# A change to a kernel

A Trainium2 kernel in Tile. Each change is traced through the code before it is run; then its result is given, and at the end why.

## The inputs

From the reference program:

~~~python
D_MODEL = 2048
BATCH = 1
SEQ = 256
DEPTH = 1
HEAD_DIM = 128
SB_HEADS = 6
SB_BLOCK = 128
DIL_GROUPS = ((128, 1), (512, 4), (2048, 16))
DIL_HEADS_PER_GROUP = 2
DIL_HEADS = DIL_HEADS_PER_GROUP * len(DIL_GROUPS)
GLA_HEADS = 4
GLA_DK = 128
GLA_DV = 256
GLA_GATE_RANK = 16
GLA_GATE_TAU = 16.0
GLA_CHUNK = 64
N_BRANCH = 3
D_FF = -(-8 * D_MODEL // (3 * 256)) * 256
N_MOD = 6
EPS = 1e-6
SB_W = SB_HEADS * HEAD_DIM
DIL_W = DIL_HEADS * HEAD_DIM
DIL_OUT_W = DIL_HEADS_PER_GROUP * HEAD_DIM
GLA_QK_W = GLA_HEADS * GLA_DK
GLA_V_W = GLA_HEADS * GLA_DV
IN_SPLITS = (SB_W, SB_W, SB_W, DIL_W, DIL_W, DIL_W, GLA_QK_W, GLA_QK_W, GLA_V_W, GLA_V_W, GLA_GATE_RANK, N_BRANCH * D_MODEL)
IN_WIDTH = sum(IN_SPLITS)
kernel_name = "hybrid_sb_dilated_gla_adaln_block"
_drawn_inputs = setup_inputs
def setup_inputs(seed: int = 0) -> dict:
    key = jax.random.key(seed)
    ks = jax.random.split(key, 20)
    L, D = DEPTH, D_MODEL
    def normal(k, shape, scale):
        return jax.random.normal(k, shape, jnp.float32) * scale
    return {
        "x": normal(ks[0], (BATCH, SEQ, D), 1.0),
        "c": normal(ks[1], (BATCH, D), 1.0),
        "w_ada": normal(ks[2], (L, D, N_MOD * D), 0.5 * D ** -0.5),
        "b_ada": normal(ks[3], (L, N_MOD * D), 0.02),
        "norm1_gain": 1.0 + normal(ks[4], (L, D), 0.02),
        "norm2_gain": 1.0 + normal(ks[5], (L, D), 0.02),
        "w_in": normal(ks[6], (L, D, IN_WIDTH), D ** -0.5),
        "sb_q_gain": 1.0 + normal(ks[7], (L, HEAD_DIM), 0.02),
        "sb_k_gain": 1.0 + normal(ks[8], (L, HEAD_DIM), 0.02),
        "dil_q_gain": 1.0 + normal(ks[9], (L, HEAD_DIM), 0.02),
        "dil_k_gain": 1.0 + normal(ks[10], (L, HEAD_DIM), 0.02),
        "w_gla_a": normal(ks[11], (L, GLA_GATE_RANK, GLA_QK_W), GLA_GATE_RANK ** -0.5),
        "b_gla_a": normal(ks[12], (L, GLA_QK_W), 0.02),
        "gla_out_gain": 1.0 + normal(ks[13], (L, GLA_DV), 0.02),
        "w_br_sb": normal(ks[14], (L, SB_W, D), SB_W ** -0.5),
        "w_br_dil": normal(ks[15], (L, DIL_OUT_W, D), DIL_OUT_W ** -0.5),
        "w_br_gla": normal(ks[16], (L, GLA_V_W, D), GLA_V_W ** -0.5),
        "w_out": normal(ks[17], (L, D, D), D ** -0.5),
        "w_ffn_in": normal(ks[18], (L, D, 2 * D_FF), D ** -0.5),
        "w_ffn_out": normal(ks[19], (L, D_FF, D), D_FF ** -0.5),
    }
def setup_inputs(seed=0):
    import zlib
    import numpy as np
    out = dict(_drawn_inputs(seed))
    spreads = {}
    factors = {'norm1_gain': 8.0,
     'norm2_gain': 8.0,
     'sb_q_gain': 28.673,
     'sb_k_gain': 30.827,
     'dil_q_gain': 8.0,
     'dil_k_gain': 8.0,
     'w_gla_a': 2.965,
     'b_gla_a': 41.957,
     'gla_out_gain': 8.0}
    for name, (base, spread) in spreads.items():
        noise = np.random.default_rng([zlib.crc32(name.encode()), seed]).standard_normal(out[name].shape)
        drawn = base * np.exp(spread * noise) if base else spread * noise
        out[name] = __import__('jax').numpy.asarray(drawn.astype(out[name].dtype))
    for name, factor in factors.items():
        out[name] = (out[name] * factor).astype(out[name].dtype)
    return out
~~~

## The kernel

This version passes the check below. Parts that the changes do not touch are left out, as marked.

~~~python
from contextlib import ExitStack, contextmanager, nullcontext
import numpy as np
import concourse.bass as bass
import concourse.tile as tile
from concourse import mybir
from concourse.masks import make_identity
from concourse._compat import with_exitstack
F32 = mybir.dt.float32
F32R = mybir.dt.float32r
U8 = mybir.dt.uint8
AF = mybir.ActivationFunctionType
ALU = mybir.AluOpType
AX = mybir.AxisListType
P = 128
T = 256
NT = T // P
D = 2048
KC = D // P
DFF = 5632
NB = 512
# ... lines 21 to 27 left out
SEG_SHIFT1, SEG_SCALE1, SEG_GATE1, SEG_SHIFT2, SEG_SCALE2, SEG_GATE2 = range(6)
# ... lines 29 to 32 left out
AHEAD = 4000
WARM = (8, 2, 2, 2, 1, 2, 2, 4)
BADA = 58
RATE_FIRST = 0.8
BLOCKS_X, BLOCKS_Y, BLOCKS_Z = (1, 2, 3, 4), (5, 6, 7, 8), (9, 10, 11, 12, 0)
TWO = 3
VISITS = ((BLOCKS_X, 1, 4, 4, 5), (BLOCKS_Z, 1, 5, 5, 7), (BLOCKS_Y, 3, 7, 7, 9), (BLOCKS_X, 4, 9, 9, 11),
# ... lines 40 to 53 left out
RANK = 16
ROW_N1, ROW_N2, ROW_SBQ, ROW_SBK, ROW_DILQ, ROW_DILK, ROW_GB, ROW_GG = 16, 32, 48, 49, 50, 51, 52, 56
def shape_constants():
    i = np.arange(P)
    low = (i[:, None] > i[None, :]).astype(np.float32)
# ... lines 59 to 68 left out
    for lv in GLA_LEVELS:
        seg = (i[:, None] // (2 * lv)) == (i[None, :] // (2 * lv))
# ... lines 71 to 75 left out
def trunk(ctx: ExitStack, tc: tile.TileContext, I, out):
    nc = tc.nc
    const = ctx.enter_context(tc.tile_pool(name="const", bufs=1))
    slot = ctx.enter_context(tc.tile_pool(name="slot", bufs=1))
    wp = ctx.enter_context(tc.tile_pool(name="wp", bufs=4))
    sp = ctx.enter_context(tc.tile_pool(name="sp", bufs=3))
    away = ctx.enter_context(tc.tile_pool(name="away", bufs=1, space=bass.MemoryType.DRAM))
# ... lines 83 to 85 left out
    def nm(base):
        uid[0] += 1
        return f"{base}_{uid[0]}"
    def S(tag, shape, dtype=F32):
        return slot.tile(shape, dtype, tag=tag, name=nm(tag))
    def small(shape, dtype=F32, bufs=8):
        return sp.tile(shape, dtype, tag="tiny", name=nm("tiny"), bufs=bufs)
    def scr(shape, dtype=F32):
        return sp.tile(shape, dtype, tag="scr", name=nm("scr"))
    def acc_bank(shape=None):
        return psa.tile(shape or [P, NB], F32, tag="acc", name=nm("acc"))
    def misc_bank(shape):
        return psm.tile(shape, F32, tag="misc", name=nm("misc"))
    @contextmanager
    def prio(offset=AHEAD):
        with tc.high_priority(offset=offset):
            start = tc.cur_priority
            yield
            n = tc.cur_priority - start
        tc.cur_priority += n
    state = {"rate": 0.0}
    bg = []
    after = []
# ... lines 109 to 121 left out
        return S(more[i], [P, 2, NB]) if i < len(more) else wp.tile([P, 2, NB], F32, tag="raw", name=nm("raw"))
    def load_weights(src, k0, k1, b, spare=(), ahead=True, late=None):
        parts = []
        step, w = 2, NB
        with prio() if ahead else nullcontext():
            for ka in range(k0, k1, step):
                n = min(step, k1 - ka)
                raw = raw_tile(state.get("load_raws", ()))
                state["load"] = nc.sync.dma_start(raw[:, :n, :], src[b, :, ka : ka + n, :])
                i = len(spare) - (k1 - ka)
                if i >= 0:
                    hi = S(spare[i], [P, step, w], F32R)
                    lo = S(spare[i + 1], [P, step, w], F32R)
                else:
                    hi = wp.tile([P, step, w], F32R, tag="whi", name=nm("whi"), bufs=4)
                    lo = wp.tile([P, step, w], F32R, tag="wlo", name=nm("wlo"), bufs=4)
                if i >= 0 and late is not None:
                    state["casts_after"] = late
                with tc.issue_after(state["casts_after"]) if "casts_after" in state else nullcontext():
                    state["cast"] = nc.scalar.copy(hi[:, :n, :], raw[:, :n, :])
                state["split"] = nc.vector.tensor_tensor(lo[:, :n, :], raw[:, :n, :], hi[:, :n, :].bitcast(F32), op=ALU.subtract)
                parts += [(hi[:, i, :], lo[:, i, :]) for i in range(n)]
        if late is not None:
            state.pop("casts_after", None)
        return parts
    def mm3(ps, lh, ll, rh, rl, start, stop, seeded=False):
        nc.tensor.matmul(ps, lh, rh, start=start, stop=False, skip_group_check=seeded)
        nc.tensor.matmul(ps, lh, rl, start=False, stop=False, skip_group_check=seeded)
        state["mm"] = nc.tensor.matmul(ps, ll, rh, start=False, stop=stop, skip_group_check=seeded)
    def block(pss, act, src, k0, k1, b, base=0, w=None, tiles=range(NT), go_on=False, more=False, seeded=False,
              steps=None, pace=None):
        if w is None:
            w = load_weights(src, k0, k1, b)
        if pace is None:
            pace = 1.0 if tiles[-1] == NT - 1 else 0.0
        for k in range(k0, k1):
            if (k - k0) % 2 == 0:
                tick(state["rate"] * pace)
            if k - k0 == DEFER and later:
                with tc.issue_after(state["mm"].ins), prio():
                    later.pop()()
            if steps and k - k0 in steps:
                with tc.issue_after(state["mm"].ins), prio():
                    steps[k - k0]()
            wh, wl = w[k - k0]
            for t in tiles:
                h, l = act(base + k, t)
                mm3(pss[t], h, l, wh, wl, k == k0 and not go_on, k == k1 - 1 and not more, seeded)
# ... lines 170 to 179 left out
        return (S(tag, [P, 2, NB], F32R) for tag in tags)
    def load_pair(src, p, b0, b1, fast, tags):
        def raw_at(b):
            raw = raw_tile(state.get("more_raws", ()))
            nc.sync.dma_start(raw, src[b, :, 2 * p : 2 * p + 2, :])
            return raw
# ... lines 186 to 192 left out
        def split(src):
# ... lines 194 to 198 left out
            else:
                hi = wp.tile([P, 2, NB], F32R, tag="whi", name=nm("whi"), bufs=4)
                lo = wp.tile([P, 2, NB], F32R, tag="wlo", name=nm("wlo"), bufs=4)
            nc.scalar.copy(hi[:, :n, :], src)
            state["split"] = sub(lo[:, :n, :], src, hi[:, :n, :].bitcast(F32))
            return [(hi[:, i, :], lo[:, i, :]) for i in range(n)]
        with prio():
            if not fast:
                return [split(raw_at(b0)), split(raw_at(b1))]
            r0, r1 = raw_at(b0), raw_at(b1)
            b11, b21 = split(r0)
# ... lines 210 to 212 left out
            (b22,) = split(r1[:, 1:2])
            sub(tb[:, 0], r1[:, 1], ta[:, 0])
            sub(tb[:, 1], r0[:, 1], tb[:, 0])
            t1, t3 = split(ta)
            t2, t4 = split(tb)
            return b11, b21, b22, t1, t3, t2, t4
    def fast_products(src, b0, b1, order, at, sums, own, other, tags, hooks={}, more=False, look=None):
        ws, splits = [], []
        def load(n):
            while len(ws) < min(n, len(order)):
                ws.append(load_pair(src, order[len(ws)][0], b0, b1, order[len(ws)][1], tags))
                splits.append(state["split"])
        soon = AHEAD if hooks or more else 2 * AHEAD
        load(look or (LOOK if hooks else len(order)))
        o = [[own([P, NB]) for _ in range(NT)] for _ in range(2)]
        shared = []
        end = len(order)
        first_fast, last_fast = (f(n for n, (_, fast) in enumerate(order) if fast) for f in (min, max))
        last_plain = max(n for n in range(last_fast) if not order[n][1])
        add = lambda dst, x: nc.vector.tensor_tensor(dst, dst, x, op=ALU.add)
        def merge(half):
            with prio(soon):
                add(o[0][half], (first, third)[half])
                add(o[1][half], u[:, 1 - half])
        for n, (p, fast) in enumerate(order):
            if look:
                state["split"] = splits[min(n + 1, end - 1)]
# ... lines 240 to 244 left out
            if n == 1 and later:
                with tc.issue_after(state["mm"].ins), prio():
                    later.pop()()
            for half in range(2):
                if n == last_fast + 2 + half:
                    merge(half)
            merged = n > last_fast
            if fast:
                if not shared:
                    shared = [other([P, NB]) for _ in range(4)]
# ... lines 255 to 258 left out
                for dst, (h, l), (wh, wl) in zip((p1, o[0][0], o[1][0], p5, p7, p6, o[0][1]), lefts, w):
                    mm3(dst, h, l, wh, wl, n == first_fast and any(dst is x for x in shared), n == last_fast)
            else:
                for c in range(2):
                    for t in range(NT):
                        for k in range(2):
                            h, l = at(2 * p + k, t)
                            closed = n == end - 1 and not more or merged or (c, t) == (1, 1) and n == last_plain
                            mm3(o[c][t], h, l, *w[c][k], n == 0 and k == 0, k == 1 and closed, merged)
            if n == last_fast:
                with prio(soon):
                    u, first, third = S("KC", [P, 2, NB]), S("T6", [P, NB]), scr([P, NB])
                    nc.scalar.copy(first, p1)
                    nc.vector.tensor_tensor(u[:, 0], p6, first, op=ALU.add)
                    nc.vector.tensor_tensor(u[:, 1], p5, u[:, 0], op=ALU.add)
                    nc.vector.tensor_tensor(third, p7, u[:, 0], op=ALU.add)
                    nc.vector.tensor_tensor(u[:, 0], p5, third, op=ALU.add)
        for half in range(2):
            if end <= last_fast + 2 + half:
                merge(half)
        return o
    def split_from_psum(hi, lo, ps):
        nc.scalar.copy(hi, ps)
        nc.vector.tensor_tensor(lo, ps, hi.bitcast(F32), op=ALU.subtract)
    ident = const.tile([P, P], F32, name="ident")
    make_identity(nc, ident)
    made = next(i for i in reversed(nc.cur_bb.bb.instructions) if i.engine == mybir.EngineType.Pool)
    eps_c = const.tile([P, 3], F32, name="eps_c")
    nc.vector.memset(eps_c[:, 2:3], 1.0)
    ones_r = const.tile([P, P], F32R, name="ones_r")
    nc.vector.tensor_copy(ones_r, eps_c[:, 2:3].to_broadcast([P, P]))
    ones = ones_r.bitcast(F32)
    nc.vector.memset(eps_c[:, 0:1], EPS)
    nc.vector.memset(eps_c[:, 1:2], 1.5)
    nc.scalar.preload_act_table_set("natural_log_exp_and_others")
    vec = const.tile([P, BADA + 6 * KC], F32, name="vec")
    pick = const.tile([P, KC], F32R, name="pick")
    nc.vector.tensor_tensor(pick, ident[:, :KC], ident[:, KC : 2 * KC], op=ALU.add)
    def spread(v, quarters, tag, first=False):
# ... lines 298 to 302 left out
        for _ in range(4 if tag == "T6" else 1):
            yield
        def behind():
            return nullcontext() if first else tc.issue_after(state["mm"].ins)
        ps = misc_bank([P, P])
        with behind():
            nc.tensor.transpose(ps, hl.bitcast(F32), ident)
        (nc.vector.tensor_copy if first else nc.scalar.copy)(vT, ps)
        yield
        for q, dst in enumerate(quarters):
            ps = misc_bank([P, NB])
            for j in range(4):
                k = 4 * q + j
                with behind():
                    state["spread"] = nc.tensor.matmul(
                        ps[:, j * P : (j + 1) * P], pick[:, k : k + 1].to_broadcast([P, P]), vT, start=True, stop=True
                    )
            if not first:
                nc.scalar.copy(dst, ps)
                yield
            else:
                state.setdefault("spreads", []).append((dst, ps))
    def rsqrt_parts(ss, inv_n, shape):
        v = small(shape)
        nc.vector.tensor_scalar(v, ss, inv_n, EPS, op0=ALU.mult, op1=ALU.add)
        y = small(shape)
        nc.scalar.activation(y, v, AF.Ln)
        nc.scalar.activation(y, y, AF.Exp, scale=-0.5)
        z = small(shape)
        nc.vector.scalar_tensor_tensor(z, y, y, v, op0=ALU.mult, op1=ALU.mult)
        nc.vector.tensor_scalar(z, z, -0.5, 1.5, op0=ALU.mult, op1=ALU.add)
        return y, z
    def rsqrt(ss, inv_n, shape):
        v = small(shape)
        nc.vector.tensor_scalar(v, ss, inv_n, EPS, op0=ALU.mult, op1=ALU.add)
        y = small(shape)
        nc.scalar.activation(y, v, AF.Ln)
        nc.scalar.activation(y, y, AF.Exp, scale=-0.5)
        z = small(shape)
        nc.vector.tensor_mul(z, y, y)
        nc.vector.tensor_mul(z, z, v)
        nc.vector.tensor_scalar(z, z, -0.5, 1.5, op0=ALU.mult, op1=ALU.add)
# ... lines 345 to 347 left out
    HALF = D // 2
    def columns_of(name):
        return const.tile([P, 2, KC], F32, name=name)
    def load_column(raw, seg, j, half):
        o = (seg * KC + j) * P
        return nc.sync.dma_start(raw, I["ada_t"][o : o + P, half * HALF : (half + 1) * HALF])
    def column_mac(v, seg, j, half, raw):
        o = BADA + seg * KC + j
        part = v[:, 0, j : j + 1]
        return nc.vector.tensor_tensor_reduce(
            out=raw, in0=raw, in1=cB[:, half * HALF : (half + 1) * HALF], scale=1.0,
            scalar=part if half else vec[:, o : o + 1], op0=ALU.mult, op1=ALU.add,
            accum_out=v[:, 1, j : j + 1] if half else part,
        )
    def scaled_gain(v, row, j0, j1):
        dst = v[:, 1, j0:j1]
        nc.vector.scalar_tensor_tensor(dst, dst, 1.0, vec[:, row + j0 : row + j1], op0=ALU.add, op1=ALU.mult)
    ADA_TAGS = ("T4", "T5", "OS0", "OS1", "OS2", "OD")
    FIRST_TAGS = ("OS0", "OS1", "OS2", "OD", "T4", "T5", "A5", "A6")
    queue = {}
    @contextmanager
    def in_order(engines=("PE", "Activation", "DVE")):
        traced = nc.cur_bb.bb.instructions
        n = len(traced)
        yield
        for i in traced[n:]:
            if i.engine.name in engines:
                if i.engine in queue:
                    tc.add_manual_dep(
                        i, queue[i.engine].name,
                        mybir.DependencyInfo(mybir.DependencyClass.NoSync, mybir.DependencyReason.DATA), reason="in_order",
                    )
                queue[i.engine] = i
    mod1 = {SEG_SHIFT1: columns_of("shift1"), SEG_SCALE1: columns_of("scale1")}
    def gains(k):
        return (mod1[seg][:, 1, k : k + 1] for seg in (SEG_SHIFT1, SEG_SCALE1))
    def chunk_macs(k, raws):
        for seg, raw in zip((SEG_SCALE1, SEG_SHIFT1), (raws[:2], raws[2:])):
            for half in range(2):
                column_mac(mod1[seg], seg, k, half, raw[half])
            if seg == SEG_SCALE1:
                scaled_gain(mod1[seg], ROW_N1, k, k + 1)
    def ada_chunks(k0, k1):
        count = 0
        for k in range(k0, k1):
            if k % 4 == 0:
                with tc.issue_after(state["split"].ins if "split" in state else queue[mybir.EngineType.DVE]):
                    normed(state["root"], k, k + 4)
            for seg in (SEG_SCALE1, SEG_SHIFT1):
                for half in range(2):
                    with prio():
                        raw = S(ADA_TAGS[count % len(ADA_TAGS)], [P, HALF])
                        load_column(raw, seg, k, half)
                        with tc.issue_after(queue[mybir.EngineType.DVE]):
                            column_mac(mod1[seg], seg, k, half, raw)
                    count += 1
                    if half and seg == SEG_SCALE1:
                        scaled_gain(mod1[seg], ROW_N1, k, k + 1)
# ... lines 406 to 430 stand in the diff
        while macs:
            mac()
            yield
    xT = [S(f"T{j}", [P, 4, T]) for j in range(4)]
    def silu_of_c():
        c = vec[:, :KC]
        turned = small([P, KC])
        nc.scalar.activation(turned, c, AF.Exp, scale=-1.0)
        nc.vector.tensor_scalar(turned, turned, 1.0, None, op0=ALU.add)
        nc.vector.reciprocal(turned, turned)
        nc.vector.tensor_mul(turned, turned, c)
        return turned
    def squares(j, tag, sums):
        sq = S(tag, [P, 4, T])
        if j < 3:
            nc.scalar.activation(sq, xT[j], AF.Square)
        else:
            nc.scalar.activation(sq[:, :2], xT[j][:, :2], AF.Square)
            nc.vector.tensor_tensor(sq[:, 2:], xT[j][:, 2:], xT[j][:, 2:], op=ALU.mult)
        nc.vector.tensor_tensor(sq[:, :2], sq[:, :2], sq[:, 2:], op=ALU.add)
        for n in range(2):
            nc.tensor.matmul(sums, ones, sq[:, n, :], start=(j, n) == (0, 0), stop=(j, n) == (3, 1))
    def root_of(sums):
        act = nc.scalar.activation
        v, y, z, r = (x for x in S("X0", [P, 4, T]).rearrange("p a t -> a p t"))
        first = xT[0][:, 0, :]
        act(y, sums, AF.Ln, bias=eps_c[:, 0:1], scale=1.0 / D)
        nc.vector.tensor_scalar(v, sums, 1.0 / D, EPS, op0=ALU.mult, op1=ALU.add)
        act(y, y, AF.Exp, scale=-0.5)
        act(z, y, AF.Square)
        nc.vector.tensor_tensor(first, first, y, op=ALU.mult)
        nc.vector.tensor_mul(z, z, v)
        nc.vector.tensor_scalar(z, z, -0.5, 1.5, op0=ALU.mult, op1=ALU.add)
        nc.vector.tensor_tensor(first, first, z, op=ALU.mult)
        nc.vector.tensor_mul(r, y, z)
        return r
    def normed(r, k0, k1):
        x = xT[k0 // 4][:, k0 % 4 : (k1 - 1) % 4 + 1]
        nc.vector.tensor_tensor(x, x, r.unsqueeze(1).to_broadcast([P, k1 - k0, T]), op=ALU.mult)
    def keep_warm(n):
        ps = acc_bank()
        for _ in range(n):
            nc.tensor.matmul(ps, ones_r, wide, start=True, stop=True)
    wide = S("H2", [P, NB], F32R)
    nc.vector.tensor_copy(wide, ones[:, 0:1].to_broadcast([P, NB]))
    hT = ([S(f"H{j}", [P, 4, T], F32R) for j in range(4)], [S(f"H{4 + j}", [P, 4, T], F32R) for j in range(4)])
    def make_h(k, early=False):
        sh, sc = gains(k)
        src = xT[k // 4][:, k % 4, :]
        hf = scr([P, T])
        hi = hT[0][k // 4][:, k % 4, :]
        nc.scalar.activation(hi, src, AF.Identity, bias=sh, scale=sc)
        if early:
            nc.vector.tensor_scalar(hf, src, sc, sh, op0=ALU.mult, op1=ALU.add)
        else:
            nc.scalar.activation(hf, src, AF.Identity, bias=sh, scale=sc)
        nc.vector.tensor_tensor(hT[1][k // 4][:, k % 4, :], hf, hi.bitcast(F32), op=ALU.subtract)
    def h_at(k, t):
        c = slice(t * P, (t + 1) * P)
        return hT[0][k // 4][:, k % 4, c], hT[1][k // 4][:, k % 4, c]
    w_in = I["w_in"]
    A = [None] * 13
    carried = []
    def proj_block(k0, k1, b, w=None, carry=False, steps=None, bank=acc_bank):
        go_on = bool(carried)
        pss = carried.pop() if go_on else [bank([P, NB]) for _ in range(NT)]
        seeded = A[b] is not None and not go_on
        if seeded:
            with prio():
                for t in range(NT):
                    nc.scalar.copy(pss[t], A[b][:, t, :])
        block(pss, h_at, w_in, k0, k1, b, w=w, go_on=go_on or seeded, more=carry, seeded=seeded or go_on, steps=steps)
        if carry:
            carried.append(pss)
            return
        evict(b, pss)
    def evict(b, pss):
        with prio():
            if A[b] is None:
# ... lines 510 to 530 stand in the diff
            lo = wp.tile([P, 2, NB], F32R, tag="wlo", name=nm("wlo"), bufs=4)
            nc.scalar.copy(hi[:, 0], raws[k, b][:, 0])
            parts[k, b] = hi[:, 0, :], lo[:, 0, :]
            parts[k, b, "lows"] = [
                lambda: nc.vector.tensor_tensor(lo[:, 0], raws[k, b][:, 0], hi[:, 0].bitcast(F32), op=ALU.subtract)
            ]
        def cast_two(k, b, single=False):
            hi = wp.tile([P, 2, NB], F32R, tag="whi", name=nm("whi"), bufs=4)
            lo = wp.tile([P, 2, NB], F32R, tag="wlo", name=nm("wlo"), bufs=4)
            for n in (0, 1) if single else (slice(0, 2),):
                nc.scalar.copy(hi[:, n], raws[k, b][:, n])
            for n in range(2):
                parts[k, b + n] = hi[:, n, :], lo[:, n, :]
            parts[k, b, "lows"] = [
                lambda n=n: nc.vector.tensor_tensor(lo[:, n], raws[k, b][:, n], hi[:, n].bitcast(F32), op=ALU.subtract)
                for n in ((0, 1) if single else (slice(0, 2),))
            ]
        def lows(k, b):
            parts[k, b, "lows"].pop(0)()
        def products(k, b, pss, start, stop):
            wh, wl = parts[k, b]
# ... lines 552 to 578 stand in the diff
            next(turned)
            keep_warm(WARM[1])
# ... lines 581 to 597 stand in the diff
                    if k == 2:
                        nc.vector.tensor_scalar(part, row, c, None, op0=ALU.mult)
                    else:
                        nc.vector.scalar_tensor_tensor(part, row, c, part, op0=ALU.mult, op1=ALU.add)
            squares(0, "X1", sums)
            keep_warm(WARM[2])
            squares(1, "X2", sums)
            keep_warm(WARM[3])
# ... lines 606 to 632 stand in the diff
            def start_block(b, k=0):
                if b not in banks:
                    banks[b] = [misc_bank([P, NB]) if b in (3, 4, 11, 12, 6, 7) else acc_bank() for _ in range(NT)]
                products(k, b, banks[b], k == 0, b not in BLOCKS_Y or k == TWO - 1)
            def columns(*which):
                for i in which:
                    seg, half = (SEG_SCALE1, SEG_SHIFT1)[i // 2], i % 2
                    column_mac(mod1[seg], seg, 1, half, rows[4 + i])
# ... lines 641 to 695 stand in the diff
                    make_h(2, True)
                    lows(2, 5)
                    cast_two(2, 7)
# ... lines 699 to 706 stand in the diff
    rs = P**-0.5
    nc.vector.tensor_scalar(qg_sb[:, 0:1], vec[:, ROW_SBQ : ROW_SBQ + 1], rs, None, op0=ALU.mult)
    nc.vector.tensor_scalar(qg_sb[:, 1:2], vec[:, ROW_DILQ : ROW_DILQ + 1], rs, None, op0=ALU.mult)
    chunks, steps = ada_chunks(TWO, KC), 0
    visits = [(b, k0, k1, m0 + (m1 - m0) * (n + 1) / len(bs)) for bs, k0, k1, m0, m1 in VISITS for n, b in enumerate(bs)]
    while steps < 4:
        next(chunks)
# ... lines 714 to 720 stand in the diff
    for _ in chunks:
        pass
# ... lines 723 to 729 stand in the diff
    nc.sync.dma_start(near, I["k_dist"][:, 0:2, :])
    nc.sync.dma_start(far, I["k_dist"][:, 2, :])
    dist = [near[:, 0, :], near[:, 1, :], far]
    lvl = kc[:, 2:4, :].bitcast(U8).rearrange("p a (b c) -> p (a b) c", c=P)
    lvl_f = S("T4", [P, len(GLA_LEVELS) + 1, P])
    nc.sync.dma_start(lvl_f, I["k_lvl"])
    nc.gpsimd.tensor_copy(lvl, lvl_f)
    wga = kc[: 2 * RANK, 4:8, :].rearrange("p a b -> p (a b)")
    for i in range(2):
        nc.sync.dma_start(wga[i * RANK : (i + 1) * RANK, :], I["w_gla_a"])
    def head(c, t):
        return A[c // 4][:, t, (c % 4) * P : (c % 4 + 1) * P]
    def head2(c):
        return A[c // 4][:, :, (c % 4) * P : (c % 4 + 1) * P]
    def heads(b):
        return A[b].rearrange("p t (h d) -> p t h d", d=P)
    def qk_norm(parts):
        n = sum(h1 - h0 for _, h0, h1, _ in parts)
        ss = small([P, NT, n])
        places, o = [], 0
        for b, h0, h1, _ in parts:
            for t in range(NT):
                for h in range(h0, h1):
                    junk = scr([P, P])
                    i = o + h - h0
                    nc.scalar.activation(junk, heads(b)[:, t, h, :], AF.Square, accum_out=ss[:, t, i : i + 1])
            places.append(slice(o, o + h1 - h0))
            o += h1 - h0
        r = rsqrt(ss.rearrange("p t h -> p (t h)"), 1.0 / P, [P, NT * n])
        r = r.rearrange("p (t h) -> p t h", t=NT)
        for (b, h0, h1, _), c in zip(parts, places):
            for t in range(NT):
                v = heads(b)[:, t, h0:h1, :]
                nc.vector.tensor_tensor(
                    v, v, r[:, t, c].unsqueeze(2).to_broadcast([P, h1 - h0, P]), op=ALU.mult
                )
    def qk_turn(parts, behind=None):
        for b, h0, h1, gain in parts:
            for h in range(h0, h1, 2):
                ps = misc_bank([P, NT, 2, P])
                for t in range(NT):
                    for i in range(2):
                        with tc.issue_after(behind) if behind is not None else nullcontext():
                            nc.tensor.transpose(ps[:, t, i, :], heads(b)[:, t, h + i, :], ident)
                nc.scalar.activation(heads(b)[:, :, h : h + 2, :], ps, AF.Copy, scale=gain(h))
    W3 = 3 * P
    osb = None
    sb_q = lambda h: qg_sb[:, 0:1]
    sb_k = lambda h: vec[:, ROW_SBK : ROW_SBK + 1]
    sb_parts = ((0, 0, 4, sb_q), (1, 0, 4, lambda h: sb_q(h) if h < 2 else sb_k(h)), (2, 0, 4, sb_k))
    def stick_breaking():
        os_ = [S(f"OS{j}", [P, 2, 2, T], F32R) for j in range(3)]
        hi = [o[:, 0] for o in os_]
        lo = [o[:, 1] for o in os_]
        both = bias.unsqueeze(1).to_broadcast([P, 2, P])
        live = {}
        def scores(h):
            cq, ck = h, N_SB + h
            z = misc_bank([P, W3])
# ... lines 789 to 791 left out
            nc.vector.tensor_tensor(d, d, both, op=ALU.add)
# ... lines 793 to 795 left out
            nc.scalar.activation(soft, soft, AF.Exp, scale=-1.0)
            nc.scalar.activation(soft, soft, AF.Ln, bias=1.0)
            nc.vector.scalar_tensor_tensor(neg, z, 0.0, soft, op0=ALU.max, op1=ALU.add)
            parts = S(f"T{4 + h % 2}", [P, 2, W3], F32R)
            nc.scalar.copy(parts[:, 0, :], neg)
# ... lines 801 to 803 left out
        def sums(h):
            lb, w, parts = live[h]
            cum = misc_bank([P, W3])
# ... lines 807 to 811 left out
        def output(h):
            w, cv = live[h][1], 2 * N_SB + h
            o = misc_bank([P, T])
# ... lines 815 to 822 left out
    def gla():
        hl = S("T6", [P, KC, 2, RANK], F32R)
        raw = wp.tile([P, KC, RANK], F32, tag="raw", name=nm("raw"))
        with prio():
            nc.sync.dma_start(raw, I["w_a"])
            hi, lo = hl[:, :, 0, :], hl[:, :, 1, :]
            nc.scalar.copy(hi, raw)
            nc.vector.tensor_tensor(lo, raw, hi.bitcast(F32), op=ALU.subtract)
        ps = misc_bank([P, T])
# ... lines 832 to 839 left out
        aT = scr([2 * RANK, T])
        nc.scalar.copy(aT, ps[: 2 * RANK, :])
        for i, b in enumerate((9, 10, 11, 12)):
            steps = {1: lambda: sb_step(2 * i), 3: lambda: sb_step(2 * i + 1)}
            if i == 0:
                steps[2] = lambda: qk_turn(sb_parts[2:], state["mm"].ins)
            proj_block(*LAST[b], b, steps=steps)
        with tc.issue_after(state["mm"].ins), prio():
# ... lines 848 to 851 left out
        for h2 in range(2):
            ps = misc_bank([P, 2, T])
# ... lines 854 to 856 left out
            for i in range(2):
                h = 2 * h2 + i
                nc.scalar.activation(pv[:, h, :], ps[:, i, :], AF.Identity, bias=vec[:, ROW_GB + h : ROW_GB + h + 1])
        nc.scalar.activation(suf, pre, AF.Abs)
        nc.scalar.activation(suf, suf, AF.Exp, scale=-1.0)
# ... lines 862 to 865 left out
        for b, sc in ((9, rs), (10, 1.0)):
            banks = []
            for h2 in range(2):
                ps = misc_bank([P, 2, NT, P])
                for i in range(2):
                    for t in range(NT):
                        nc.tensor.transpose(ps[:, i, t, :], head(4 * b + 2 * h2 + i, t), ident)
                banks.append(ps)
            v = A[b].rearrange("p a (b t) -> p (a b) t", t=T)
            for h2 in range(2):
                nc.scalar.activation(
                    v[:, 2 * h2 : 2 * h2 + 2, :], banks[h2].rearrange("p h t d -> p h (t d)"), AF.Copy, scale=sc
                )
            qk.append(A[b].rearrange("p a b -> p (a b)"))
# ... lines 880 to 885 left out
        def scatter_diagonal():
            for t in range(NT):
                ps = misc_bank([P, N_GLA, P])
                for h in range(N_GLA):
                    nc.tensor.matmul(ps[:, h, :], at(kT, h, t), at(qT, h, t), start=True, stop=True)
                nc.vector.copy_predicated(
                    sc_same[:, t * N_GLA : (t + 1) * N_GLA, :],
                    lvl[:, len(GLA_LEVELS), :].unsqueeze(1).to_broadcast([P, N_GLA, P]), ps
                )
        def scatter(level, f, L):
            n, ns = P - L, P // (2 * L)
            odd = lambda x: x.rearrange("p (s two l) -> p s two l", two=2, l=L)[:, :, 1, :]
            ps = misc_bank([P, NT * N_GLA, P // 2])
# ... lines 899 to 906 left out
            nc.vector.copy_predicated(
                dst, mask.unsqueeze(1).to_broadcast([n, NT * N_GLA, ns, L]),
# ... lines 909 to 911 left out
        for li, L in enumerate(GLA_LEVELS + (P,)):
# ... lines 913 to 915 left out
            nc.scalar.activation(fv[:, :, 0, :], sw[:, :, 0, :], AF.Exp, scale=1.0 / 16.0)
            nc.scalar.activation(fv[:, :, 1, :], pw[:, :, 1, :], AF.Exp, scale=1.0 / 16.0)
            nc.vector.tensor_mul(fv[:, :, 0, :], fv[:, :, 0, :], kw[:, :, 0, :])
            nc.vector.tensor_mul(fv[:, :, 1, :], fv[:, :, 1, :], qw[:, :, 1, :])
            if L < P:
                scatter(li, f, L)
                ns = N_GLA * T // (2 * L)
                nc.vector.tensor_tensor(
                    sw[:, :, 0, :], sw[:, :, 0, :], pw[:, :, 1, L - 1 : L].to_broadcast([P, ns, L]), op=ALU.add
                )
                nc.vector.tensor_tensor(
                    pw[:, :, 1, :], pw[:, :, 1, :], pw[:, :, 0, L - 1 : L].to_broadcast([P, ns, L]), op=ALU.add
                )
            else:
                ps = misc_bank([P, N_GLA, P])
                for h in range(N_GLA):
                    nc.tensor.matmul(ps[:, h, :], at(f, h, 0), at(f, h, 1), start=True, stop=True)
                nc.scalar.copy(sc_cross, ps)
        def vh(h, t):
            return A[11 + h // 2][:, t, (h % 2) * T : (h % 2 + 1) * T]
# ... lines 936 to 1004 left out
                state["rows"] = nc.vector.tensor_scalar(p[:, a:b], p[:, a:b], coef[:, t, h : h + 1], None, op0=ALU.mult)
# ... lines 1006 to 1032 left out
    def columns(seg, v):
        if seg == SEG_SCALE2:
            scaled_gain(v, ROW_N2, 0, KC)
        mod2[seg] = v[:, 1, :]
        yield
    def rows_of(name, v, tags):
        rows = [S(tag, [P, 2 * NB]) for tag in tags]
        quarters = [a[:, c : c + NB] for a in rows for c in (0, NB)]
        yield from spread(v[:, 1, :], quarters, {"gate1": "T6", "gate2": "X0"}[name])
        state[name] = quarters
    def background():
        for seg in (SEG_SHIFT2, SEG_SCALE2, SEG_GATE1, SEG_GATE2):
# ... lines 1045 to 1076 left out
    for j in range(2):
        pss = [acc_bank() for _ in range(NT)]
# ... lines 1079 to 1086 left out
    def gate_block(n, br, steps=None):
        pss = [acc_bank() for _ in range(NT)]
# ... lines 1089 to 1097 left out
    def gate_pair(br, order, own, other, rooms, raws=()):
# ... lines 1099 to 1181 left out
    def transpose_split(src, hi, lo, t, bank=misc_bank):
# ... lines 1183 to 1187 left out
    def y_block(n, banks=(acc_bank, misc_bank, acc_bank)):
# ... lines 1189 to 1191 left out
        ):
            pss = [banks[br]([P, NB]) for _ in range(NT)]
# ... lines 1194 to 1245 left out
        nc.scalar.activation(junk, xr, AF.Square, accum_out=x2ss[:, t, n : n + 1])
# ... lines 1247 to 1256 left out
    def norm2_turn(t, xs):
        c = slice(t * P, (t + 1) * P)
        banks = []
# ... lines 1260 to 1264 left out
        for j, ps in enumerate(banks):
            hf = S(("OD", "T6")[j - 2], [P, 4, P]) if t == 0 and j >= 2 else scr([P, 4, P])
            h2_raw[j, t] = hf
            for i in range(4):
                k = 4 * j + i
                sh, sc = sh2[:, k : k + 1], sc2[:, k : k + 1]
# ... lines 1271 to 1281 left out
    def put_away(n):
        x2_away.append(away.tile([P, NT, NB], F32, tag=f"x2_{n}", name=nm("x2")))
# ... lines 1284 to 1290 left out
    for n in range(3):
        state["rate"] = RATES_OP[n]
        pss = [acc_bank() for _ in range(NT)]
# ... lines 1294 to 1303 left out
    while SEG_SCALE2 not in mod2:
# ... lines 1305 to 1341 left out
    state["raws"], state["tiles"] = 1, 0
# ... lines 1343 to 1420 left out
        for _ in range(n):
# ... lines 1422 to 1440 left out
    block(o[0], act_at, w_fo, REST, KF, 2, go_on=True, seeded=True)
# ... lines 1442 to 1444 left out
    n, pss = 3, o[1]
    w = load_weights(w_fo, CUT, KF, n)
    block(pss, act_at, None, CUT, KF, 0, w=w, tiles=(0,), go_on=True, seeded=True)
# ... lines 1448 to 1469 left out
def kernel(**inputs):
# ... lines 1471 to 1479 left out
    w_in = given["w_in"]
# ... lines 1481 to 1499 left out
~~~

## The check

Each version is built for the chip and then run in the instruction-level simulator with its race detector on. The run must end, and the outputs must be finite and agree with the reference within bounds. A version can fail by a data race, a semaphore race, a deadlock, NaN or inf, wrong values, a read of memory that it has not written, or a refusal by the build. The simulator fills memory that was never written with NaN and refuses most reads of bytes that still belong to an earlier tile. Tile gives a tile its slot at its first write; tiles of one tag take their slots in the order in which the code first writes them, while other ready work may be reordered; a deadlock over slots is found when the kernel is built.

## Change 1, to the kernel above

~~~diff
--- before.py
+++ after.py
@@ -406,25 +406,26 @@
                     if half and seg == SEG_SHIFT1:
                         make_h(k)
                     yield
-    ring = {"tags": ("AR0", "AR1"), "n": 0}
+    ring = {"tags": ("AR0", "AR1", "OD"), "n": 0}
     def araw(shape, dtype=F32):
         ring["n"] += 1
         return S(ring["tags"][ring["n"] % len(ring["tags"])], shape, dtype)
     macs = []
     def mac():
         v, seg, j, half, raw, done = macs.pop(0)
-        with tc.issue_after(state["split"].ins):
+        with tc.issue_after(state["mm"].ins):
             column_mac(v, seg, j, half, raw)
         if done is not None:
             after.append(done)
     def ada_segment_steps(v, seg, done):
         for j in range(KC):
             for half in range(2):
-                while len(macs) >= len(ring["tags"]) - ring.get("spare", len(ring["tags"]) > 3):
+                while len(macs) >= len(ring["tags"]) - ring.get("spare", len(ring["tags"]) > 2):
                     mac()
                 raw = araw([P, HALF])
-                with prio(), tc.issue_after(state["loads_after"]) if "loads_after" in state else nullcontext():
-                    load_column(raw, seg, j, half)
+                with tc.issue_after(state["loads_after"]) if "loads_after" in state else nullcontext():
+                    with prio(), tc.issue_after(state["mm"].ins):
+                        load_column(raw, seg, j, half)
                 macs.append((v, seg, j, half, raw, done if (j, half) == (KC - 1, 1) else None))
                 yield
     def last_macs():
@@ -510,21 +511,35 @@
                 A[b] = S(f"A{b}", [P, NT, NB])
             for t in range(NT):
                 nc.scalar.copy(A[b][:, t, :], pss[t])
+    pending = []
+    def visit(k0, k1, b, bank, carry):
+        pss = [bank([P, NB]) for _ in range(NT)]
+        with prio():
+            for t in range(NT):
+                nc.scalar.copy(pss[t], A[b][:, t, :])
+        w = load_weights(w_in, k0, k1, b)
+        with tc.issue_after(state["cast"].ins):
+            for _ in range(min(2, len(pending))):
+                evict(*pending.pop(0))
+        block(pss, h_at, w_in, k0, k1, b, w=w, go_on=True, more=carry, seeded=True)
+        (carried if carry else pending).append(pss if carry else (b, pss))
     def first_chunks():
         rows = [S(tag, [P, 4, 2 * P] if i < 4 else [P, HALF]) for i, tag in enumerate(FIRST_TAGS)]
         raws, parts = {}, {}
         def load_mods(k, which):
             for i in which:
                 load_column(rows[4 * k + i], (SEG_SCALE1, SEG_SHIFT1)[i // 2], k, i % 2)
-        def load_two(k, b, single=False):
-            raw = raws[k, b] = wp.tile([P, 2, NB], F32, tag="raw", name=nm("raw"))
+        def raw_at(tag):
+            return S(tag, [P, 2, NB]) if tag else wp.tile([P, 2, NB], F32, tag="raw", name=nm("raw"))
+        def load_two(k, b, single=False, tag=None):
+            raw = raws[k, b] = raw_at(tag)
             for n in range(2) if single else (slice(0, 2),):
                 if single:
                     nc.sync.dma_start(raw[:, n, :], w_in[b + n, :, k, :])
                 else:
                     nc.sync.dma_start(raw, w_in[b : b + 2, :, k, :].rearrange("b p c -> p b c"))
-        def load_one(k, b):
-            raw = raws[k, b] = wp.tile([P, 2, NB], F32, tag="raw", name=nm("raw"))
+        def load_one(k, b, tag):
+            raw = raws[k, b] = raw_at(tag)
             nc.sync.dma_start(raw[:, 0, :], w_in[b, :, k, :])
         def cast_one(k, b):
             hi = wp.tile([P, 2, NB], F32R, tag="whi", name=nm("whi"), bufs=4)
@@ -552,27 +567,29 @@
             for i, l, r in ((0, 0, wh), (1, 1, wh), (2, 0, wl)):
                 for t in range(NT):
                     nc.tensor.matmul(pss[t], h_at(k, t)[l], r, start=start and i == 0, stop=stop and i == 2)
-        def x_in(j, a, b):
-            nc.sync.dma_start(xT[j][:, a:b], I["x_t"][:, 4 * j + a : 4 * j + b, :])
-        def mods_in(j, a, b):
-            nc.sync.dma_start(rows[j][:, a:b], I["ada_0"][:, 4 * j + a : 4 * j + b, :])
         nc.sync.dma_start(vec, I["k_vec"])
         for j in range(4):
             nc.sync.dma_start(xT[j], I["x_t"][:, 4 * j : 4 * j + 4, :])
         for j, a, b in ((0, 0, 4), (1, 0, 4), (2, 0, 4), (3, 0, 2), (3, 2, 4)):
             nc.sync.dma_start(rows[j][:, a:b], I["ada_0"][:, 4 * j + a : 4 * j + b, :])
         load_two(0, 1, True)
-        for b in (3, 9, 11):
-            load_two(0, b)
+        load_two(0, 3)
         load_mods(1, (0, 1))
+        load_two(0, 9)
+        load_mods(1, (2, 3))
+        load_two(0, 11)
         spare = acc_bank()
         def keep_warm(n):
             for _ in range(n):
                 nc.tensor.matmul(spare, ones_r, wide, start=True, stop=True)
         with in_order():
             csil = silu_of_c()
-            near1 = small([P, 1])
-            nc.vector.tensor_scalar(near1, vec[:, BADA + SEG_SCALE1 * KC : BADA + SEG_SCALE1 * KC + 1], 1.0, None, op0=ALU.add)
+            gain = vec[:, ROW_N1 : ROW_N1 + 1]
+            o = [BADA + seg * KC for seg in (SEG_SCALE1, SEG_SHIFT1)]
+            near = small([P, 1])
+            nc.vector.scalar_tensor_tensor(near, vec[:, o[0] : o[0] + 1], 1.0, gain, op0=ALU.add, op1=ALU.mult)
+            diag = S("X0", [P, 2, P])
+            nc.vector.tensor_scalar(diag[:, 0], ident, gain, None, op0=ALU.mult)
             keep_warm(WARM[0])
             turned = spread(csil, [cB[:, q * NB : (q + 1) * NB] for q in range(4)], "KC", True)
             next(turned)
@@ -581,17 +598,13 @@
             for _ in turned:
                 pass
             sums = acc_bank([P, T])
-            mods = [acc_bank([P, 1]) for _ in range(2)]
+            mods = acc_bank([P, 2 * P])
             part = S("T6", [P, 2 * P])
-            def by_pe(lhs, k, stop=False):
-                for i in range(2):
-                    c = slice(i * P, (i + 1) * P)
-                    nc.tensor.matmul(
-                        mods[i], lhs[:, c], eps_c[:, 2:3] if k is None else csil[:, k : k + 1], start=k == 0, stop=stop
-                    )
+            def by_pe(lhs, rhs, k, stop=False):
+                nc.tensor.matmul(mods, lhs, rhs, start=k == 0, stop=stop)
             def on_pe(*ks):
                 for k in ks:
-                    by_pe(rows[k // 4][:, k % 4, :], k)
+                    by_pe(csil[:, k : k + 1].to_broadcast([P, P]), rows[k // 4][:, k % 4, :], k)
             def on_dve(*ks):
                 for k in ks:
                     row, c = rows[k // 4][:, k % 4, :], csil[:, k : k + 1]
@@ -606,27 +619,33 @@
             squares(2, "AR0", sums)
             keep_warm(WARM[4])
             squares(3, "AR1", sums)
-            on_dve(2, 3)
+            on_dve(2, 3, 6, 7)
             on_pe(0, 1)
             r = state["root"] = root_of(sums)
-            keep_warm(WARM[5])
-            on_pe(4, 5)
-            on_dve(6, 7)
-            keep_warm(WARM[6])
-            on_pe(8, 9)
+            on_pe(4, 5, 8, 9, 10, 11)
+            on_dve(14, 15)
+            on_pe(12, 13)
+            by_pe(ones, part, None, True)
             for dst, ps in state["spreads"]:
                 nc.scalar.copy(dst, ps)
-            on_dve(10, 11)
-            on_pe(12, 13)
-            by_pe(part, None)
-            on_pe(14)
-            by_pe(rows[3][:, 3, :], 15, True)
+            load_one(0, 0, "X1")
+            load_two(0, 5, tag="X2")
+            load_two(0, 7, tag="AR0")
+            load_two(1, 5, tag="AR1")
+            load_two(1, 7, tag="KC")
+            rows.extend(S(tag, [P, HALF]) for tag in FIRST_TAGS[:4])
+            load_mods(2, range(4))
+            load_two(2, 5, tag="KD")
+            load_two(2, 7)
             cast_two(0, 1, True)
             lows(0, 1)
-            sh, sc = (mod1[seg][:, 1, 0:1] for seg in (SEG_SHIFT1, SEG_SCALE1))
-            nc.vector.scalar_tensor_tensor(sc, mods[0], near1, vec[:, ROW_N1 : ROW_N1 + 1], op0=ALU.add, op1=ALU.mult)
-            o = BADA + SEG_SHIFT1 * KC
-            nc.vector.tensor_tensor(sh, mods[1], vec[:, o : o + 1], op=ALU.add)
+            for i, seg in enumerate((SEG_SCALE1, SEG_SHIFT1)):
+                col = slice(i * P, (i + 1) * P)
+                nc.vector.tensor_tensor_reduce(
+                    out=part[:, col], in0=mods[:, col], in1=ident if i else diag[:, 0], scale=1.0,
+                    scalar=vec[:, o[1] : o[1] + 1] if i else near, op0=ALU.mult, op1=ALU.add,
+                    accum_out=mod1[seg][:, 1, 0:1],
+                )
             keep_warm(WARM[7])
             make_h(0, True)
             banks = {}
@@ -641,55 +660,48 @@
                     if i == 1:
                         scaled_gain(mod1[seg], ROW_N1, 1, 2)
             lows(0, 1)
-            load_one(0, 0)
-            load_mods(1, (2, 3))
             cast_two(0, 3)
             lows(0, 3)
-            load_two(0, 5)
+            columns(0)
             cast_two(0, 9)
-            lows(0, 9)
-            load_two(0, 7)
-            normed(r, 1, 4)
             start_block(1)
             evict(1, banks[1])
+            lows(0, 9)
+            columns(1)
             cast_two(0, 11)
+            start_block(2)
             lows(0, 11)
-            load_two(1, 5)
-            columns(0, 1)
-            start_block(2)
+            columns(2)
+            cast_one(0, 0)
             evict(2, banks[2])
             start_block(3)
+            lows(0, 0)
+            columns(3)
+            normed(r, 1, 2)
+            cast_two(0, 5)
             evict(3, banks[3])
-            cast_one(0, 0)
-            lows(0, 0)
-            load_two(1, 7)
-            rows.extend(S(tag, [P, HALF]) for tag in FIRST_TAGS[:4])
-            load_mods(2, range(4))
-            columns(2, 3)
             start_block(4)
+            lows(0, 5)
+            make_h(1, True)
+            cast_two(0, 7)
             evict(4, banks[4])
             start_block(9)
+            lows(0, 7)
             evict(9, banks[9])
-            cast_two(0, 5)
-            lows(0, 5)
-            load_two(2, 5)
             start_block(10)
+            cast_two(1, 5)
             evict(10, banks[10])
-            cast_two(0, 7)
-            lows(0, 7)
-            load_two(2, 7)
             start_block(11)
+            lows(1, 5)
+            normed(r, 2, 4)
+            cast_two(1, 7)
             evict(11, banks[11])
-            make_h(1, True)
             start_block(12)
+            lows(1, 7)
             evict(12, banks[12])
-            cast_two(1, 5)
-            lows(1, 5)
             start_block(0)
+            chunk_macs(2, rows[8:12])
             evict(0, banks[0])
-            cast_two(1, 7)
-            lows(1, 7)
-            chunk_macs(2, rows[8:12])
             for k in range(TWO):
                 if k == 2:
                     cast_two(2, 5)
@@ -699,8 +711,8 @@
                     lows(2, 7)
                 for b in BLOCKS_Y:
                     start_block(b, k)
-        for b in BLOCKS_Y:
-            evict(b, banks[b])
+        evict(5, banks[5])
+        pending.extend((b, banks[b]) for b in (6, 8, 7))
     with prio(30000):
         first_chunks()
     qg_sb = const.tile([P, 2], F32, name="qgains")
@@ -714,7 +726,8 @@
         steps += 1
     state["load_raws"] = ("X1", "X2", "AR0", "AR1", "KC", "KD")
     for n, (b, k0, k1, until) in enumerate(visits):
-        proj_block(k0, k1, b, carry=n == len(visits) - 1, bank=(acc_bank, misc_bank)[n % 2 if n < len(visits) - 1 else 0])
+        last = n == len(visits) - 1
+        visit(k0, k1, b, acc_bank if last or n % 2 == 0 else misc_bank, last)
         while steps < 4 * (until - TWO):
             next(chunks, None)
             steps += 1
@@ -723,7 +736,8 @@
     kc = S("KC", [P, 8, P])
     low_r, bias = S("T3", [P, P], F32R), kc[:, 1, :]
     low = S("T5", [P, P])
-    nc.sync.dma_start(low, I["k_low"])
+    with prio():
+        nc.sync.dma_start(low, I["k_low"])
     nc.scalar.copy(low_r, low)
     nc.sync.dma_start(bias, I["k_bias"])
     near, far = S("KD", [P, 2, 3 * P]), S("X0", [P, 3 * P])
~~~

### Trace

1. The diff, hunk by hunk.
 - Ring: tags go from AR0, AR1 to AR0, AR1, OD; `mac()` is put under `issue_after(state["mm"].ins)`; the spare threshold goes from 3 to 2; the `load_column` contexts are nested differently.
 - New `pending` list and `visit()`: seeds banks from A[b], loads weights, evicts up to two pending blocks, then multiplies.
 - `load_two` and `load_one` take a tag (X1, X2, AR0, AR1, KC, KD), through `raw_at`.
 - `x_in` and `mods_in` are removed; initial loads are reordered; `near1` becomes `near`; new `diag = S("X0", [P, 2, P])`.
 - `mods` becomes one bank [P, 256] instead of two [P, 1]; `by_pe` swaps operand roles.
 - k values are redistributed between PE and DVE; loads move up; the first gain column is taken by `tensor_tensor_reduce`.
 - Casts, lows, products and evictions of the first chunks are reordered.
 - BLOCKS_Y: only 5 is evicted at once; 6, 8, 7 go to `pending`.
 - The visits loop calls `visit`; `k_low` is loaded under `prio()`.

2. Ring. With three tags, `len(macs) >= 3 - True` drains until fewer than two macs are outstanding, so a new tile makes two live at most out of three slots. The old bound was 2 - False = 2, with two slots. `state["mm"]` is set by `mm3`, and the visits run `mm3` before the background rate is raised in the printed lines. The new `issue_after(state["mm"].ins)` contexts name an earlier PE matmul, so they add no edge from the DVE macs or the `nc.sync` loads. Whether OD is also held by the dilated output while the ring cycles lies in left-out lines, so nothing is concluded there.

3. `visit`, first trips. At the end of `first_chunks` the live pairs are 5 (acc), 6 (misc), 7 (misc), 8 (acc); 5 is evicted. Visit 0, b=1, acc: takes the pair of 5, seeds from A[1], evicts 6 and 8, leaves pending = [7, 1]. Visit 1, b=2, misc: takes the pair of 6, evicts 7 and 1, leaves [2]. Visit 2, b=3, acc: the pair of 8 is free; evicts 2, leaves [3]. A middle trip keeps one pending block. The last trip pops that one and appends to `carried`, so `pending` ends empty. No visit needs a pair whose eviction stands later in the code.

4. Do seeds accumulate? The Trainium skill's PSUM page says ScalarE writes do not change the `has_written` bits, so a seed is added to only where an earlier matmul left the bit set. The printed first-chunk products of 5, 6, 7 and 8 start on all NB = 512 columns of their banks, which sets those bits, and the visits issue no `start=True`. The seeds hold.

5. `mods` arithmetic. `on_pe` takes 0, 1, 4, 5, 8, 9, 10, 11, 12, 13; `on_dve` takes 2, 3, 6, 7, 14, 15: all sixteen once. DVE begins with k == 2, the initialising branch. PE begins with k == 0, the only start; `None == 0` is false for the closing product with `ones`. With the broadcast `csil` column stationary, each output row m holds the sum over p of csil[p, k] * row[p, n], so the diagonal of columns 0:128 is scale and that of 128:256 is shift. 256 fp32 columns take 1 KiB of one bank.

6. `tensor_tensor_reduce` operands: `mods` is the only PSUM tensor input, `ident` or `diag[:, 0]` is in SBUF, the start value is [P, 1]. For scale: gain * mods[p, p] + (b + 1) * gain, which is the wanted (1 + b + mods) * gain. For shift: mods[p, 128 + p] + b. Values agree. `part` is overwritten after PE reads it, a dependency that Tile tracks.

7. Lifetime of `diag`. Its slot is tag X0 of `slot`, made with `bufs=1`, so X0 has one slot. First write: `nc.vector.tensor_scalar(diag[:, 0], ident, gain, None, op0=ALU.mult)`, before `keep_warm(WARM[0])`. Last read: `in1=ident if i else diag[:, 0]` in the i = 0 `tensor_tensor_reduce`, after all PE products of `mods`. Does another X0 tile get its first write between the two?

8. It does. `r = state["root"] = root_of(sums)` stands between them, and `root_of` opens with `v, y, z, r = (x for x in S("X0", [P, 4, T])...)`. Its first writes are `act(y, sums, AF.Ln, ...)` on ScalarE and `nc.vector.tensor_scalar(v, sums, ...)` on VectorE. Each needs the X0 slot, which `diag` owns until its last reader has run.

9. Could the last reader be moved ahead of `root_of`? Everything here is traced under `with in_order():`, which adds a NoSync edge from each PE, Activation and DVE instruction to the one before it on its engine. The i = 0 reduction on DVE is traced after `root_of`'s `tensor_scalar(v, ...)`, so it has to follow it. Then:
 - `tensor_scalar(v, ...)` waits for the release of `diag`;
 - the release waits for the reduction;
 - the reduction waits on the DVE order for `tensor_scalar(v, ...)`.
 That is a cycle. A second path runs through ScalarE: the spread copies after `root_of` follow the Ln, which also needs X0.

10. Could the two tiles fit side by side? Same tag, one buffer: the slot is sized to the larger, [4, 256] fp32 = 4 KiB per partition, and is held by one tile at a time. `diag` was written first, so it holds the slot. The old code had no such tile: X0 was first written by `root_of`, and `near1` was a `small` tile from the eight-deep "tiny" tag.

11. Other reused tags. X1, X2, AR0, AR1: their `squares` tiles are last read by the sums matmuls, traced before the new loads. KC: the printed transpose of the `spread` tile comes earlier in the code. OS0 to OS2 and OD: rows 0 to 3 are read for the last time before `rows.extend`; KD has no earlier printed user. The "raw" tag has four buffers: (0,1), (0,3), (0,9), (0,11), then (2,7), whose DMA waits for the casts and lows of (0,1); SP is not among the `in_order` engines and those casts do not need (2,7). A5 and A6, rows 6 and 7, are read by `columns(2)` and `columns(3)` before evictions write those tags. These close.

12. Weighing. Visits, seeds, the new product form and the other tags hold as far as printed. The X0 tile does not: it is live across `root_of`, which needs the sole X0 slot, while the forced engine order keeps the releasing read behind `root_of`. The cycle exists on every schedule and does not rest on left-out lines. The forecast is that the build finds a deadlock over slot X0.

Verdict before the run: it deadlocks (chance of passing: 3 in 100).

### Result

The version deadlocked.

~~~text
DeadlockException: Deadlock detected!
Tile X0_44_220 (needed by I-221, InstActivation from kernel.py::458) is waiting for a slot of tag 'X0' of pool 'slot' (bufs=1); all of that tag's slots are held by X0_30_146.
Tile OD_53_258 (needed by I-262, InstDMACopy from kernel.py::353) is waiting for a slot of tag 'OD' of pool 'slot' (bufs=1); all of that tag's slots are held by OD_18_110.
Tile raw_55_265 (needed by I-266, InstDMACopy from kernel.py::540) is waiting for a slot of tag 'raw' of pool 'wp' (bufs=4); all of that tag's slots are held by raw_23_125, raw_24_128, raw_25_132, raw_26_136.
Tile T4_117_528 (needed by I-529, InstDMACopy from kernel.py::353) is waiting for a slot of tag 'T4' of pool 'slot' (bufs=1); all of that tag's slots are held by T4_19_111.
Tile T5_118_531 (needed by I-532, InstDMACopy from kernel.py::353) is waiting for a slot of tag 'T5' of pool 'slot' (bufs=1); all of that tag's slots are held by T5_20_112.
Tile OS0_119_535 (needed by I-536, InstDMACopy from kernel.py::353) is waiting for a slot of tag 'OS0' of pool 'slot' (bufs=1); all of that tag's slots are held by OS0_50_255.
Tile OS1_120_538 (needed by I-539, InstDMACopy from kernel.py::353) is waiting for a slot of tag 'OS1' of pool 'slot' (bufs=1); all of that tag's slots are held by OS1_51_256.
Tile X1_124_549 (needed by I-550, InstDMACopy from kernel.py::130) is waiting for a slot of tag 'X1' of pool 'slot' (bufs=1); all of that tag's slots are held by X1_45_245.
Tile X2_127_555 (needed by I-556, InstDMACopy from kernel.py::130) is waiting for a slot of tag 'X2' of pool 'slot' (bufs=1); all of that tag's slots are held by X2_46_247.
Tile OS2_132_586 (needed by I-587, InstDMACopy from kernel.py::353) is waiting for a slot of tag 'OS2' of pool 'slot' (bufs=1); all of that tag's slots are held by OS2_52_257.
Tile AR0_135_593 (needed by I-594, InstDMACopy from kernel.py::130) is waiting for a slot of tag 'AR0' of pool 'slot' (bufs=1); all of that tag's slots are held by AR0_47_249.
[cut]
~~~

## Trying a fix

Steps 7 to 9 found this fault. In the message X0_30_146 is `diag`, and X0_44_220 is the `root_of` tile, whose Ln is I-221. The repair must give `diag` a slot not wanted before its reduction; A8 waits for `evict` of block 8, far later.

~~~diff
--- before.py
+++ after.py
@@ -589,5 +589,5 @@
             near = small([P, 1])
             nc.vector.scalar_tensor_tensor(near, vec[:, o[0] : o[0] + 1], 1.0, gain, op0=ALU.add, op1=ALU.mult)
-            diag = S("X0", [P, 2, P])
+            diag = S("A8", [P, 2, P])
             nc.vector.tensor_scalar(diag[:, 0], ident, gain, None, op0=ALU.mult)
             keep_warm(WARM[0])
~~~

The Ln then finds X0 free, and the reduction follows in the forced order. The next printed A8 tile is written by the eviction of pending block 8, after products that need the gains, so no cycle arises there. `diag` takes 1 KiB of a 4 KiB slot. The weight slots (`whi`, `wlo`, four each) also close when walked in order. The main risk is a second fault behind the first, likely OD in the ring against left-out users. Chance of passing: 64 in 100.

The patched version passed the check.

The run confirms that placing `diag` under tag X0 was the fault, and that slot A8 is free for it in time; the patched version was not run on a chip. The patch cures the fault for the check, adds no printed wait ahead of the reduction and gives up no part of the change. The feared clash over OD, which rested on left-out users, did not show. A7 looks open in the same way, but was not tried.

## Why change 1 failed

The rule comes from the code and the message together: a tile of a one-buffer tag must have its last reader traced before the next tile of that tag is first written, wherever a forced engine order or a data dependency would keep that reader behind. Before the change `root_of` made the first printed X0 tile, and `near1` lived in the eight-deep "tiny" tag, so nothing held the slot.

On a chip. The build stops while the instructions are being ordered, so no program exists and nothing reaches a chip.

The trace in hindsight. Steps 7 to 9 decided it, and they hold.

Step 9 leaves its ScalarE path unfinished: it goes on through `cast_two(0, 1, True)` and `lows(0, 1)` to the reduction.

Step 3 rests on bank counts that the printed lines leave out, and step 2 leaves OD's later holders open. The patched version keeps the seeds, `pending` and the three-tag ring, which settles those doubts for the check. The trace named no second fault, and none showed.

To carry over. When a change adds a tile under a reused one-buffer tag inside an ordered section, check whether any later-traced tile of that tag is first written before the new tile's last reader. If forced engine order or a data dependency keeps that reader behind the second tile's users, the slot can never be released.
